# A change to a kernel

A Trainium2 kernel in raw Bass for eight cores. Each change is traced through the code before it is run; then its result is given, and at the end why.

## The inputs

From the reference program:

~~~python
D_MODEL = 1024
BATCH = 8
SEQ = 4096
DEPTH = 1
ATTN_WIDTH = D_MODEL // 2
HGRN_WIDTH = D_MODEL - ATTN_WIDTH
MIX_WIDTH = ATTN_WIDTH + HGRN_WIDTH
ATTN_HEAD_DIM = 64
ATTN_HEADS = ATTN_WIDTH // ATTN_HEAD_DIM
HGRN_EXPAND = 128
HGRN_HEADS = HGRN_WIDTH // HGRN_EXPAND
DILATED_PATTERNS = ((128, 1), (512, 4), (2048, 16))
ATTN_BLOCK = 128
ROPE_THETA = 500000.0
ROPE_DIMS = ATTN_HEAD_DIM // 4
HGRN_CHUNK = 64
NORM_EPS = 1e-6
IN_COLS = 4 * ATTN_WIDTH + 4 * HGRN_WIDTH
def setup_inputs(seed: int = 0) -> dict:
    key = jax.random.key(seed)
    ks = jax.random.split(key, 10)
    x = jax.random.normal(ks[0], (BATCH, SEQ, D_MODEL), jnp.float32)
    offset = jax.random.randint(ks[1], (BATCH, 1), 0, 4096, dtype=jnp.int32)
    positions = (offset + jnp.arange(SEQ, dtype=jnp.int32)[None, :]).astype(jnp.int32)
    w_in = jax.random.normal(ks[2], (DEPTH, D_MODEL, IN_COLS), jnp.float32) * D_MODEL ** -0.5
    w_out = jax.random.normal(ks[3], (DEPTH, MIX_WIDTH, D_MODEL), jnp.float32) * MIX_WIDTH ** -0.5
    mix_norm_w = 1.0 + 0.02 * jax.random.normal(ks[4], (DEPTH, D_MODEL), jnp.float32)
    attn_out_norm_w = 1.0 + 0.02 * jax.random.normal(ks[5], (DEPTH, ATTN_WIDTH), jnp.float32)
    hgrn_out_norm_w = 1.0 + 0.02 * jax.random.normal(ks[6], (DEPTH, HGRN_WIDTH), jnp.float32)
    hgrn_lb_raw = 0.1 * jax.random.normal(ks[7], (DEPTH + 1, HGRN_WIDTH), jnp.float32)
    final_norm_w = 1.0 + 0.02 * jax.random.normal(ks[8], (D_MODEL,), jnp.float32)
    return {"x": x, "positions": positions, "w_in": w_in, "w_out": w_out,
            "mix_norm_w": mix_norm_w, "attn_out_norm_w": attn_out_norm_w,
            "hgrn_out_norm_w": hgrn_out_norm_w, "hgrn_lb_raw": hgrn_lb_raw,
            "final_norm_w": final_norm_w}
~~~

## The kernel

This version passes the check below. Parts that the changes do not touch are left out, as marked.

~~~python
import contextlib
import numpy as np
import concourse.bass as bass
import concourse.mybir as mybir
from concourse.bass_utils import run_bass_kernel_spmd
F32 = mybir.dt.float32
BF16 = mybir.dt.bfloat16
I32 = mybir.dt.int32
AF = mybir.ActivationFunctionType
ALU = mybir.AluOpType
D = 1024
EPS = 1e-6
ROPE_THETA = 500000.0
PATTERNS = (1, 4, 16)
TWO_PI = 2.0 * np.pi
def _split_2pi():
    c1 = 6.28125
    r = TWO_PI - c1
    c2 = np.float32(r)
    c2 = (c2.view(np.uint32) & np.uint32(0xFFFFF000)).view(np.float32)
    c3 = np.float32(r - float(c2))
    return float(c1), float(c2), float(c3)
C_G = 0
C_AW = 8
C_HW = 12
C_LB0 = 16
C_LB1 = 20
C_INVF = 24
C_SGN = 25
C_HPI = 26
C_EPS = 27
C_ONE = 28
C_IDENT = 32
C_PERM = 160
C_AMASK = 288
C_M2 = 544
C_RST = 672
NCST = 1184
def _const_table():
# ... lines 40 to 60 left out
    am = np.concatenate([(q >= k), (q <= k)], axis=1).astype(np.float32)
    c[:, C_AMASK:C_AMASK + 256] = am
    s = np.arange(128)[:, None]
    t = np.arange(128)[None, :]
# ... lines 65 to 71 left out
def build(S=4096):
    NST = S // 512
    nc = bass.Bass("TRN2", target_bir_lowering=False)
    x_d = nc.dram_tensor("x", [S, D], F32, kind="ExternalInput").ap()
    pos_d = nc.dram_tensor("pos", [128, S], I32, kind="ExternalInput").ap()
    win_d = nc.dram_tensor("w_in", [D, 4096], F32, kind="ExternalInput").ap()
    wout_d = nc.dram_tensor("w_out", [D, D], F32, kind="ExternalInput").ap()
    cst_d = nc.dram_tensor("cst", [128, NCST], F32, kind="ExternalInput").ap()
    fnw_d = nc.dram_tensor("fnw", [128, D], F32, kind="ExternalInput").ap()
    out_d = nc.dram_tensor("out", [S, D], F32, kind="ExternalOutput").ap()
    hnT_d = nc.dram_tensor("hnT_scr", [NST, 128, 8 * 512], BF16, kind="Internal").ap()
    sg_d = nc.dram_tensor("sg_scr", [4, 128, S], BF16, kind="Internal").ap()
    v_d = nc.dram_tensor("v_scr", [S, 768], BF16, kind="Internal").ap()
# ... lines 85 to 91 left out
    with stack:
        def sem(name):
            return stack.enter_context(nc.semaphore(name))
        def pool_of(st_):
            def sb(name, shape, dt):
                return st_.enter_context(nc.sbuf_tensor(name, list(shape), dt))
            def ps(name, shape, dt):
                return st_.enter_context(nc.psum_tensor(name, list(shape), dt))
            return sb, ps
        sb, _ = pool_of(stack)
        CST = sb("CST", [128, NCST], F32)
# ... lines 103 to 108 left out
        tmp4b = sb("tmp4b", [128, 4], F32)
        eps_ap = CST[:, C_EPS:C_EPS + 1]
        hs = contextlib.ExitStack()
        sb, ps = pool_of(hs)
        WH = sb("WH", [128, 8, 2048], BF16)
# ... lines 114 to 121 left out
        TH = sb("TH", [128, 4, 512], F32)
        QS = sb("QS", [128, 4, 512], F32)
        SG = sb("SG", [128, 4, 512], BF16)
        Vt = sb("Vt", [128, 4, 512], BF16)
        KK = sb("KK", [128, 4, 512], F32)
        CUM = sb("CUM", [128, 4, 512], F32)
        E2 = sb("E2", [128, 4, 512], F32)
        qdec = sb("qdec", [128, 4, 512], BF16)
        kinvb = sb("kinvb", [128, 4, 512], BF16)
        kend = sb("kend", [128, 4, 512], BF16)
        kendT = sb("kendT", [128, 4, 4, 128], BF16)
        attm = sb("attm", [128, 4, 512], BF16)
        stS = [sb(f"stS{i}", [128, 8, 128], F32) for i in range(3)]
        stC = sb("stC", [128, 4, 128], F32)
        stB = [sb(f"stB{i}", [128, 8, 128], BF16) for i in range(3)]
        SQ = sb("SQ", [128, 512], BF16)
        LNR = sb("LNR", [128, 512], F32)
        Rr = sb("Rr", [128, 512], F32)
        Y1 = sb("Y1", [128, 512], F32)
        yh = sb("yh", [128, 4, 512], BF16)
        ptr = ps("ptr", [128, 1024], BF16)
        pp = [ps(f"pp{i}", [128, 512], F32) for i in range(2)]
        pa = ps("pa", [128, 512], F32)
        pkv = [ps(f"pkv{i}", [128, 4, 128], F32) for i in range(2)]
        po = [ps(f"po{i}", [128, 512], F32) for i in range(2)]
        RING = [("pp0", pp[0]), ("pp1", pp[1]), ("pa", pa), ("po0", po[0]), ("po1", po[1])]
        TRB = [("ptr", ptr[:]),
               ("pkv0", pkv[0].bitcast(BF16)[:].rearrange("p a b -> p (a b)")),
               ("pkv1", pkv[1].bitcast(BF16)[:].rearrange("p a b -> p (a b)")),
               ("pp0", pp[0].bitcast(BF16)[:])]
        wstg = [CUM[:].rearrange("p h t -> p (h t)"), E2[:].rearrange("p h t -> p (h t)")]
        hs.close()
        sb, _ = pool_of(stack)
        qT = sb("qT", [128, 4, S], BF16)
        ab = contextlib.ExitStack()
        sb, _ = pool_of(ab)
        kT = sb("kT", [128, 4, S], BF16)
        as_ = contextlib.ExitStack()
        sb, ps = pool_of(as_)
        WA = sb("WA", [128, 8, 2048], BF16)
        wsta = [sb(f"wsta{i}", [128, 1024], F32) for i in range(2)]
        permb = sb("permb", [128, 128], BF16)
        hnTa = [sb(f"hnTa{i}", [128, 8, 512], BF16) for i in range(2)]
        posi = sb("posi", [128, 512], I32)
        posf = sb("posf", [128, 512], F32)
        ang = sb("ang", [128, 512], F32)
        ki = sb("ki", [128, 512], I32)
        kf = sb("kf", [128, 512], F32)
        r1 = sb("r1", [128, 512], F32)
        r2 = sb("r2", [128, 512], F32)
        aab = sb("aab", [128, 512], F32)
        COS = [sb(f"COS{i}", [128, 512], F32) for i in range(2)]
        SIN = [sb(f"SIN{i}", [128, 512], F32) for i in range(2)]
        Qb = [sb(f"Qb{i}", [128, 512], BF16) for i in range(2)]
        T1 = [sb(f"T1{i}", [128, 512], F32) for i in range(2)]
        T2 = [sb(f"T2{i}", [128, 512], F32) for i in range(2)]
        sgt = [sb(f"sgt{i}", [128, 512], BF16) for i in range(2)]
        vst = [sb(f"vst{i}", [128, 4, 192], BF16) for i in range(2)]
        ppa = [ps(f"ppa{i}", [128, 512], F32) for i in range(6)]
        pqa = [ps(f"pqa{i}", [128, 512], F32) for i in range(2)]
        as_.close()
        LAG = 2
        bs = contextlib.ExitStack()
        sb, ps = pool_of(bs)
        acc = sb("acc16", [128, 2, S], F32)
        accF = [sb(f"accF{i}", [128, 2, 512], F32) for i in range(2)]
        maskb = sb("maskb", [128, 2, 2, 256], BF16)
        VW = {d: sb(f"VW{d}", [128, 32, 192], BF16) for d in PATTERNS}
        P16 = [sb(f"P16_{i}", [128, 2, 512], BF16) for i in range(4)]
        P4 = [sb(f"P4_{i}", [128, 2, 512], BF16) for i in range(4)]
        P1 = [sb(f"P1_{i}", [128, 2, 512], BF16) for i in range(4)]
        scx = sb("scx", [128, 2], F32)
        SQX = sb("SQX", [128, 512], BF16)
        SQY = sb("SQY", [128, 512], BF16)
        LNRb = sb("LNRb", [128, 512], F32)
        Rrb = sb("Rrb", [128, 512], F32)
        Y1b = sb("Y1b", [128, 512], F32)
        sgl = [sb(f"sgl{i}", [128, 512], BF16) for i in range(2)]
        psc = [ps(f"psc{i}", [128, 2, 512], F32) for i in range(2)]
        pO = [ps(f"pO{i}", [128, 2, 512], F32) for i in range(2)]
        mask2 = maskb[:].rearrange("p h k q -> p h (k q)")
        bs.close()
        ab.close()
        cs = contextlib.ExitStack()
        sb, ps = pool_of(cs)
        WOa = sb("WOa", [128, 4, 1024], BF16)
        wstc = [sb(f"wstc{i}", [128, 1024], F32) for i in range(2)]
        fnw = sb("fnw_sb", [128, D], F32)
        zt = [sb(f"zt{i}", [128, 4, 1024], F32) for i in range(2)]
        junkc = sb("junkc", [128, 1024], BF16)
        ssc = sb("ssc", [128, 4], F32)
        lnrc = sb("lnr4c", [128, 4], F32)
        rstdc = sb("rstdc", [128, 4], F32)
        pc = [ps(f"pc{i}", [128, 512], F32) for i in range(8)]
        cs.close()
        s_cst = sem("cst")
        s_con = sem("con")
        s_tmp4 = sem("tmp4")
        s_tmp4b = sem("tmp4b")
        s_end = {k: sem("end_" + k) for k in ("pe", "act", "dve", "pool")}
        s_wst = [sem(f"wst{i}") for i in range(2)]
        s_WH = sem("WH")
        s_xt = [sem(f"xt{i}") for i in range(2)]
        s_ss = sem("ss")
        s_lnr = sem("lnr")
        s_rstd = sem("rstd")
        s_hn = sem("hn")
        s_tr = sem("tr")
        s_hnT = sem("hnT")
        s_hnTo = sem("hnTo")
        s_pj = sem("pj")
        s_TH = sem("TH")
        s_Ff = sem("Ff")
        s_KK = sem("KK")
        s_QS = sem("QS")
        s_SG = sem("SG")
        s_LF = sem("LF")
        s_CUM = sem("CUM")
        s_E1 = sem("E1")
        s_E2 = sem("E2")
        s_Vt = sem("Vt")
        s_qdec = sem("qdec")
        s_KINV = sem("KINV")
        s_kinvb = sem("kinvb")
        s_kend = sem("kend")
        s_kt = sem("kt")
        s_kendT = sem("kendT")
        s_pa = sem("pa")
        s_attm = sem("attm")
        s_stC0 = sem("stC0")
        s_pkv = sem("pkv")
        s_st = sem("st")
        s_stB = sem("stB")
        s_po = sem("po")
        s_SQ = sem("SQ")
        s_sum = sem("sum")
        s_LNR = sem("LNR")
        s_Rr = sem("Rr")
        s_Y1 = sem("Y1")
        s_yh = sem("yh")
        s_xadd = sem("xadd")
        s_part = [sem(f"part{i}") for i in range(2)]
        s_wsta = [sem(f"wsta{i}") for i in range(2)]
        s_WA = sem("WA")
        s_hnTa = [sem(f"hnTa{i}") for i in range(2)]
        s_posi = sem("posi")
        s_tab = sem("tab")
        s_cos = sem("cos")
        s_pja = sem("pja")
        s_Qb = sem("Qb")
        s_pqa = sem("pqa")
        s_T1 = sem("T1")
        s_T2 = sem("T2")
        s_qk = sem("qk")
        s_vone = sem("vone")
        s_vst = sem("vst")
        s_vo = [sem(f"vo{i}") for i in range(2)]
        s_sgt = sem("sgt")
        s_sgo = [sem(f"sgo{i}") for i in range(2)]
        s_mkb = sem("mkb")
        s_scx = sem("scx")
        s_VW = {d: sem(f"VW{d}") for d in PATTERNS}
        s_sc = sem("sc")
        s_exp = sem("exp")
        s_msk = sem("msk")
        s_pv = sem("pv")
        s_ev = sem("ev")
        s_sgl = [sem(f"sgl{i}") for i in range(2)]
        s_SQY = sem("SQY")
        s_pU = sem("pU")
        s_LNRb = sem("LNRb")
        s_Rrb = sem("Rrb")
        s_Y1b = sem("Y1b")
        s_yT = sem("yT")
        s_fnw = sem("fnw")
        s_wstc = [sem(f"wstc{i}") for i in range(2)]
        s_WOa = sem("WOa")
        s_zt = [sem(f"zt{i}") for i in range(2)]
        s_pc = sem("pc")
        s_zadd = sem("zadd")
        s_ssc = sem("ssc")
        s_lnrc = sem("lnrc")
        s_rstdc = sem("rstdc")
        s_zn = sem("zn")
        s_out = [sem(f"out{i}") for i in range(2)]
        def stage_wait(e, n, me):
            for k in ("pe", "act", "dve", "pool"):
                if k != me:
                    e.wait_ge(s_end[k], n)
        def u_pj(st, u):
            return st * 24 + u
        def sp_h(e):
            e.dma_start(out=CST[:], in_=cst_d).then_inc(s_cst, 16)
            for dc in range(8):
                if dc >= 2:
                    e.wait_ge(s_WH, dc - 1)
                e.dma_start(out=wstg[dc % 2], in_=win_v[dc][:, 2048:4096]).then_inc(s_wst[dc % 2], 16)
            for h in H4:
                e.wait_ge(s_WH, 8 + h - 1)
                e.dma_start(out=wstg[h % 2][:, 0:1024], in_=wout_v[4 + h]).then_inc(s_wst[h % 2], 16)
            for st in range(2):
                e.dma_start(out=xt[st][:], in_=x_v[st]).then_inc(s_xt[st], 16)
            e.wait_ge(s_hnT, 4)
            e.dma_start(out=hnT_d[0], in_=hnT[:].rearrange("p c t -> p (c t)")).then_inc(s_hnTo, 16)
            for st in range(NST):
                b = st % 2
                if st + 1 < NST:
                    e.wait_ge(s_hnT, 4 * (st + 2))
                    e.dma_start(out=hnT_d[st + 1], in_=hnT[:].rearrange("p c t -> p (c t)")).then_inc(s_hnTo, 16)
                e.wait_ge(s_xadd, 8 * (st + 1))
                e.dma_start(out=out_v[st], in_=xt[b][:]).then_inc(s_part[b], 16)
                if st + 2 < NST:
                    e.wait_ge(s_part[b], 16 * (st // 2 + 1))
                    e.dma_start(out=xt[b][:], in_=x_v[st + 2]).then_inc(s_xt[b], 16)
        def pe_h(e):
            free = {}
            def bank(name):
                if name in free:
                    e.wait_ge(*free[name])
            def mm_proj(u, st, lhs, rhs, evicted):
                name, t = RING[u_pj(st, u) % 5]
                bank(name)
                free[name] = evicted
                for dc in range(8):
                    ins = e.matmul(out=t[:], lhsT=lhs(dc), rhs=rhs(dc), start=(dc == 0), stop=(dc == 7))
                ins.then_inc(s_pj, 1)
            def x_tr(st, j):
                name, t = TRB[j]
                e.wait_ge(s_hn, 4 * st + j + 1)
                bank(name)
                free[name] = (s_hnT, 4 * st + j + 1)
                for dc in range(8):
                    ins = e.transpose(out=t[:, dc * 128:(dc + 1) * 128], in_=hn[:, j, dc * 128:(dc + 1) * 128], identity=identb[:])
                ins.then_inc(s_tr, 1)
            def stage1(st, h):
                i = st * 4 + h
# ... lines 358 to 361 left out
                for j in H4:
                    js = slice(j * 128, (j + 1) * 128)
                    ins = e.matmul(out=pa[:, js], lhsT=kinvb[:, h, js], rhs=qdec[:, h, js], start=(j == 0), stop=(j == 3))
                ins.then_inc(s_pa, 1)
                e.wait_ge(s_kendT, 2 * st + h // 2 + 1)
                e.wait_ge(s_Vt, 4 * (st + 1))
# ... lines 368 to 370 left out
                for c in range(8):
                    j, r0 = c // 2, (c % 2) * 64
                    ins = e.matmul(out=pkv[c % 2][:, c // 2, :], lhsT=kendT[r0:r0 + 64, h, j, :], rhs=Vt[r0:r0 + 64, j, h * 128:(h + 1) * 128], start=True, stop=True)
                    if c >= 6:
                        ins.then_inc(s_pkv, 1)
            def stage2(st, h):
                i = st * 4 + h
# ... lines 378 to 382 left out
                for c in range(8):
                    j = c // 2
                    if c % 2 == 0:
                        e.matmul(out=pob[:, j * 128:(j + 1) * 128], lhsT=Vt[:, j, h * 128:(h + 1) * 128], rhs=attm[:, h, j * 128:(j + 1) * 128], start=(c == 0), stop=False)
                    ins = e.matmul(out=pob[:, c * 64:(c + 1) * 64], lhsT=stB[sbuf][:, c, :], rhs=qdec[:, h, c * 64:(c + 1) * 64], start=False, stop=(c == 7))
                ins.then_inc(s_po, 1)
                e.wait_ge(s_SQ, i + 1)
                bank("pp1")
# ... lines 391 to 396 left out
            for st in range(NST):
# ... lines 398 to 406 left out
                for rnd in range(2):
                    name, t = TRB[rnd]
                    bank(name)
                    free[name] = (s_kendT, 2 * st + rnd + 1)
                    for hh in range(2):
                        h = rnd * 2 + hh
                        e.wait_ge(s_kend, 4 * st + h + 1)
                        for j in H4:
                            col = (hh * 4 + j) * 128
                            ins = e.transpose(out=t[:, col:col + 128], in_=kend[:, h, j * 128:(j + 1) * 128], identity=identb[:])
                    ins.then_inc(s_kt, 1)
                if st + 1 < NST:
                    for j in H4:
# ... lines 420 to 429 left out
                for j in H4:
                    for dh in range(2):
# ... lines 432 to 435 left out
                        for h in H4:
                            ins = e.matmul(out=t[:], lhsT=yh[:, h, j * 128:(j + 1) * 128], rhs=WOh[:, h, dh * 512:(dh + 1) * 512], start=(h == 0), stop=(h == 3))
                        ins.then_inc(s_pj, 1)
            e.wait_ge(s_xadd, 8 * NST)
            e.wait_ge(s_SQ, 4 * NST)
            e.nop().then_inc(s_end["pe"], 1)
        def act_h(e):
            def x_rstd(st):
                e.wait_ge(s_ss, 4 * (st + 1))
                e.activation(out=lnr4[:], in_=ss[:], func=AF.Ln, scale=1.0 / D, bias=eps_ap).then_inc(s_lnr, 1)
                e.wait_ge(s_lnr, st + 1)
                if st:
                    e.wait_ge(s_hn, 4 * st)
                e.activation(out=rstd[:], in_=lnr4[:], func=AF.Exp, scale=-0.5).then_inc(s_rstd, 1)
            def x_evict(st, j):
                e.wait_ge(s_tr, 4 * st + j + 1)
                if st:
                    e.wait_ge(s_pj, u_pj(st - 1, 15) + 1)
                    e.wait_ge(s_hnTo, 16 * st)
                e.activation(out=hnT[:, :, j * 128:(j + 1) * 128], in_=TRB[j][1].rearrange("p (c t) -> p c t", t=128), func=AF.Copy).then_inc(s_hnT, 1)
            def proj_of(st, u):
                e.wait_ge(s_pj, u_pj(st, u) + 1)
                return RING[u_pj(st, u) % 5][1]
            def stage1(st, h):
                i, sbuf = st * 4 + h, h % 3
                if st:
                    e.wait_ge(s_st, 8 * (i - 4) + 8)
                else:
                    e.wait_ge(s_stC0, 1)
                if i >= 3:
                    e.wait_ge(s_po, (st * 4 + h - 3 if h >= 3 else 4 * st - 4 + (3 if h == 0 else h)) + 1)
                e.activation(out=stB[sbuf][:, 0, :], in_=stC[:, h, :], func=AF.Copy).then_inc(s_stB, 1)
                e.wait_ge(s_st, 8 * i + 7)
                e.activation(out=stB[sbuf][:, 1:8, :], in_=stS[sbuf][:, 1:8, :], func=AF.Copy).then_inc(s_stB, 1)
            def stage2(st, h):
                i = st * 4 + h
                e.wait_ge(s_po, i + 1)
                if i:
                    e.wait_ge(s_sum, i)
                e.activation(out=SQ[:], in_=po[h % 2][:], func=AF.Square).then_inc(s_SQ, 1)
                e.wait_ge(s_sum, i + 1)
                e.activation(out=LNR[:], in_=pp[1][:], func=AF.Ln, scale=1.0 / 128, bias=eps_ap).then_inc(s_LNR, 1)
                e.wait_ge(s_LNR, i + 1)
                if i:
                    e.wait_ge(s_Y1, i)
                e.activation(out=Rr[:], in_=LNR[:], func=AF.Exp, scale=-0.5).then_inc(s_Rr, 1)
# ... lines 482 to 527 left out
        def dve_h(e):
            def x_norm(st):
# ... lines 530 to 533 left out
                for j in H4:
                    if st or j:
                        e.wait_ge(s_ss, 4 * st + j)
                    e.scalar_tensor_tensor(out=junk[:], in0=xt[b][:, j, :], scalar=1.0, in1=xt[b][:, j, :], op0=ALU.mult, op1=ALU.mult, accum_out=ss[:, j:j + 1]).then_inc(s_ss, 1)
                e.wait_ge(s_rstd, st + 1)
                for j in H4:
                    if st:
                        e.wait_ge(s_tr, 4 * st - 4 + j + 1)
                    e.tensor_scalar(out=hn[:, j, :], in0=xt[b][:, j, :], scalar1=rstd[:, j:j + 1], scalar2=None, op0=ALU.mult).then_inc(s_hn, 1)
            def stage1(st, h):
                i, sbuf = st * 4 + h, h % 3
                e.wait_ge(s_pa, i + 1)
                e.tensor_tensor(out=attm[:, h, :], in0=pa[:], in1=m2b[:].rearrange("p c t -> p (c t)"), op=ALU.mult).then_inc(s_attm, 1)
                if i >= 3:
                    e.wait_ge(s_stB, 2 * (st * 4 + h - 3 if h >= 3 else 4 * st - 4 + (3 if h == 0 else h)) + 2)
                for c in range(8):
# ... lines 550 to 558 left out
                    if c == 7:
                        e.wait_ge(s_stB, 2 * i + 1)
                    e.scalar_tensor_tensor(out=dst, in0=src, scalar=TH[:, h, c * 64 + 63:c * 64 + 64], in1=pkv[c % 2][:, c // 2, :], op0=ALU.mult, op1=ALU.add).then_inc(s_st, 1)
            def stage2(st, h):
                i = st * 4 + h
                e.wait_ge(s_Rr, i + 1)
                if i:
                    e.wait_ge(s_yh, i)
                e.scalar_tensor_tensor(out=Y1[:], in0=po[h % 2][:], scalar=CST[:, C_HW + h:C_HW + h + 1], in1=Rr[:], op0=ALU.mult, op1=ALU.mult).then_inc(s_Y1, 1)
                e.wait_ge(s_Y1, i + 1)
                if st:
                    e.wait_ge(s_pj, u_pj(st - 1, 23) + 1)
                e.tensor_tensor(out=yh[:, h, :], in0=Y1[:], in1=SG[:, h, :], op=ALU.mult).then_inc(s_yh, 1)
            e.wait_ge(s_cst, 16)
            e.tensor_copy(out=identb[:], in_=CST[:, C_IDENT:C_IDENT + 128])
            e.memset(ap=onesb[:], constant=1.0)
            for r in H4:
                ins = e.tensor_copy(out=m2b[:, r, :], in_=CST[:, C_M2:C_M2 + 128])
            ins.then_inc(s_con, 1)
            e.tensor_tensor(out=tmp4[:], in0=CST[:, C_LB0:C_LB0 + 4], in1=CST[:, C_LB1:C_LB1 + 4], op=ALU.subtract).then_inc(s_tmp4, 1)
            e.wait_ge(s_tmp4b, 1)
            e.tensor_scalar(out=lbA[:], in0=tmp4b[:], scalar1=-0.25, scalar2=0.25, op0=ALU.mult, op1=ALU.add)
            e.tensor_scalar(out=lbB[:], in0=tmp4b[:], scalar1=0.25, scalar2=0.75, op0=ALU.mult, op1=ALU.add).then_inc(s_con, 1)
            for dc in range(8):
                e.wait_ge(s_wst[dc % 2], 16 * (dc // 2 + 1))
                e.tensor_scalar(out=WH[:, dc, :], in0=wstg[dc % 2], scalar1=CST[:, C_G + dc:C_G + dc + 1], scalar2=None, op0=ALU.mult).then_inc(s_WH, 1)
            for h in H4:
                e.wait_ge(s_wst[h % 2], 16 * (4 + h // 2 + 1))
# ... lines 587 to 589 left out
            for st in range(NST):
                b = st % 2
                for h in H4:
                    i = st * 4 + h
                    e.wait_ge(s_TH, i + 1)
                    e.tensor_scalar(out=TH[:, h, :], in0=TH[:, h, :], scalar1=lbA[:, h:h + 1], scalar2=lbB[:, h:h + 1], op0=ALU.mult, op1=ALU.add).then_inc(s_Ff, 1)
                    e.wait_ge(s_Ff, i + 1)
                    if st:
                        e.wait_ge(s_KINV, i - 3)
                    e.tensor_scalar(out=KK[:, h, :], in0=TH[:, h, :], scalar1=-1.0, scalar2=1.0, op0=ALU.mult, op1=ALU.add).then_inc(s_KK, 1)
                if st + 1 < NST:
                    x_norm(st + 1)
                for h in H4:
                    i = st * 4 + h
                    e.wait_ge(s_LF, i + 1)
                    if st:
                        e.wait_ge(s_E2, i - 3)
                    e.tensor_tensor_scan(out=CUM[:, h, :], data0=CST[:, C_RST:C_RST + 512], data1=TH[:, h, :], initial=0.0, op0=ALU.mult, op1=ALU.add).then_inc(s_CUM, 1)
                for j in H4:
                    i = st * 4 + j
# ... lines 610 to 614 left out
                    e.wait_ge(s_QS, i + 1)
                    e.tensor_tensor(out=qdec[:, j, :], in0=QS[:, j, :], in1=TH[:, j, :], op=ALU.mult).then_inc(s_qdec, 1)
                    e.wait_ge(s_E2, i + 1)
                    e.wait_ge(s_KK, i + 1)
                    e.tensor_tensor(out=E2[:, j, :], in0=KK[:, j, :], in1=E2[:, j, :], op=ALU.mult).then_inc(s_KINV, 1)
                for h in H4:
                    i = st * 4 + h
# ... lines 622 to 626 left out
                    if st:
                        e.wait_ge(s_kt, 2 * st)
                    e.tensor_tensor(out=kend[:, h, :].rearrange("p (c t) -> p c t", t=64), in0=E2[:, h, :].rearrange("p (c t) -> p c t", t=64), in1=cd_bc, op=ALU.mult).then_inc(s_kend, 1)
                stage1(st, 0)
                stage1(st, 1)
# ... lines 632 to 645 left out
        def pool_h(e):
            e.memset(ap=stC[:], constant=0.0).then_inc(s_stC0, 1)
            e.wait_ge(s_stC0, 1)
            e.nop().then_inc(s_end["pool"], 1)
# ... lines 650 to 660 left out
            def load(st):
                if st >= 2:
                    e.wait_ge(s_pja, 16 * (st - 1))
                e.dma_start(out=hnTa[st % 2][:].rearrange("p c t -> p (c t)"), in_=hnT_d[st]).then_inc(s_hnTa[st % 2], 16)
            def load_pos(st):
                if st:
                    e.wait_ge(s_tab, 9 * st - 8)
                e.dma_start(out=posi[:], in_=pos_d[:, st * 512:(st + 1) * 512]).then_inc(s_posi, 16)
# ... lines 669 to 682 left out
        def pe_a(e):
            stage_wait(e, 1, "pe")
            free = {}
            def proj(st, u, evicted):
# ... lines 687 to 691 left out
                for dc in range(8):
                    if 8 <= u < 12:
                        j = u - 8
                        ins = e.matmul(out=ppa[i][:], lhsT=hnTa[st % 2][:, dc, j * 128:(j + 1) * 128], rhs=WA[:, dc, 1024:1536], start=(dc == 0), stop=(dc == 7))
                    else:
                        ins = e.matmul(out=ppa[i][:], lhsT=WA[:, dc, col0:col0 + 128], rhs=hnTa[st % 2][:, dc, :], start=(dc == 0), stop=(dc == 7))
                ins.then_inc(s_pja, 1)
            def rot(st, u):
                n = st * 8 + u
                e.wait_ge(s_Qb, n + 1)
                if n >= 2:
                    e.wait_ge(s_T2, n - 1)
                e.matmul(out=pqa[n % 2][:], lhsT=permb[:], rhs=Qb[n % 2][:], start=True, stop=True).then_inc(s_pqa, 1)
# ... lines 705 to 715 left out
        def act_a(e):
            stage_wait(e, 1, "act")
            def tables(st):
                if st >= 2:
                    e.wait_ge(s_T1, 8 * (st - 1))
                    e.wait_ge(s_T2, 8 * (st - 1))
                e.wait_ge(s_tab, 9 * st + 9)
                e.activation(out=COS[st % 2][:], in_=aab[:], func=AF.Sin, scale=-1.0, bias=CST[:, C_HPI:C_HPI + 1]).then_inc(s_cos, 1)
                e.activation(out=SIN[st % 2][:], in_=r2[:], func=AF.Sin, scale=CST[:, C_SGN:C_SGN + 1]).then_inc(s_cos, 1)
            tables(0)
            for st in range(NST):
# ... lines 727 to 752 left out
        def dve_a(e):
            stage_wait(e, 1, "dve")
            e.tensor_copy(out=permb[:], in_=CST[:, C_PERM:C_PERM + 128])
            for dc in range(8):
                for hf in range(2):
                    e.wait_ge(s_wsta[hf], 16 * (dc + 1))
                    e.tensor_scalar(out=WA[:, dc, hf * 1024:(hf + 1) * 1024], in0=wsta[hf][:], scalar1=CST[:, C_G + dc:C_G + dc + 1], scalar2=None, op0=ALU.mult).then_inc(s_WA, 1)
            def tables(st):
                n = 9 * st
# ... lines 762 to 765 left out
                e.wait_ge(s_tab, n + 1)
                e.tensor_scalar(out=ang[:], in0=posf[:], scalar1=CST[:, C_INVF:C_INVF + 1], scalar2=None, op0=ALU.mult).then_inc(s_tab, 1)
                e.wait_ge(s_tab, n + 2)
                e.tensor_scalar(out=ki[:], in0=ang[:], scalar1=float(1.0 / TWO_PI), scalar2=None, op0=ALU.mult).then_inc(s_tab, 1)
                e.wait_ge(s_tab, n + 3)
                e.tensor_copy(out=kf[:], in_=ki[:]).then_inc(s_tab, 1)
                e.wait_ge(s_tab, n + 4)
                e.scalar_tensor_tensor(out=r1[:], in0=kf[:], scalar=-c1, in1=ang[:], op0=ALU.mult, op1=ALU.add).then_inc(s_tab, 1)
                e.wait_ge(s_tab, n + 5)
                e.scalar_tensor_tensor(out=r2[:], in0=kf[:], scalar=-c2, in1=r1[:], op0=ALU.mult, op1=ALU.add).then_inc(s_tab, 1)
                e.wait_ge(s_tab, n + 6)
                e.scalar_tensor_tensor(out=r1[:], in0=kf[:], scalar=-c3, in1=r2[:], op0=ALU.mult, op1=ALU.add).then_inc(s_tab, 1)
                e.wait_ge(s_tab, n + 7)
                e.tensor_scalar(out=r2[:], in0=r1[:], scalar1=float(np.pi), scalar2=float(-np.pi), op0=ALU.min, op1=ALU.max).then_inc(s_tab, 1)
                e.wait_ge(s_tab, n + 8)
                e.scalar_tensor_tensor(out=aab[:], in0=r2[:], scalar=-1.0, in1=r2[:], op0=ALU.mult, op1=ALU.max).then_inc(s_tab, 1)
            def rot(st, u):
                n = st * 8 + u
                e.wait_ge(s_Qb, n + 1)
                e.wait_ge(s_cos, 2 * st + 2)
                if n >= 2:
                    e.wait_ge(s_qk, n - 1)
                e.tensor_tensor(out=T1[n % 2][:], in0=Qb[n % 2][:], in1=COS[st % 2][:], op=ALU.mult).then_inc(s_T1, 1)
                e.wait_ge(s_pqa, n + 1)
                e.tensor_tensor(out=T2[n % 2][:], in0=pqa[n % 2][:], in1=SIN[st % 2][:], op=ALU.mult).then_inc(s_T2, 1)
            tables(0)
            for st in range(NST):
# ... lines 793 to 812 left out
        UPC = 16 + 4 * NST
        NU = 4 * UPC
        NSUM = 4 * NST
        def tok(d, r, j, nb=1):
            s0 = r + d * 128 * j
            return slice(s0, s0 + d * (128 * nb - 1) + 1, d)
        def split(g):
            c, v = divmod(g, UPC)
            if v < 16:
                return c, 16, v, 0
            return c, (4 if (v - 16) % 4 < 2 else 1), (v - 16) // 4, (v - 16) % 2
        def key_blocks(g):
            c, d, n, k = split(g)
            if d == 16:
                return [(tok(16, n, b), tok(16, n, b, 2 - b), 2 - b) for b in range(2)]
            if d == 4:
                nb = 2 if n + 1 < NST else 1
                return [(tok(4, 2 * k + b, n), tok(4, 2 * k + b, n, nb), nb) for b in range(2)]
            res = []
            for b in range(2):
                j = 4 * n + 2 * k + b
                nb = 2 if j + 1 < 4 * NST else 1
                res.append((tok(1, 0, j), tok(1, 0, j, nb), nb))
            return res
        def cols_of(t, g):
            nb0, nb1 = [b[2] for b in key_blocks(g)]
            if nb0 == 1:
                return t[:].rearrange("p h (k q) -> p h k q", k=2)[:, :, :, 0:128]
            return t[:, :, 0:256 + nb1 * 128]
        def prob(g):
            c, d, n, k = split(g)
            if d == 16:
                return P16[n % 4]
            return (P4 if d == 4 else P1)[(n % 2) * 2 + k]
        def last_value(g):
            c, d, n, k = split(g)
            if d == 4 and n + 1 < NST:
                return g + 4
            if d == 1 and k == 1 and n + 1 < NST:
                return g + 3
            return g
        prob_prev = {}
        seen = {}
        for g in range(NU):
            p = prob(g)
            prob_prev[g] = seen.get(p.name)
            seen[p.name] = g
        def pieces(g):
            c, d, n, k = split(g)
            res = []
            if d == 16:
                base = (n % 2) * 256
                res.append((g, 0, 256, slice(base, base + 256), 16, 2 * n))
                res.append((g, 256, 128, slice(base + 128, base + 256), 16, 2 * n + 1))
            elif d == 4:
                for b in range(2):
# ... lines 869 to 882 left out
        GPC = 8 + NST
        def group_of(g):
            c, d, n, k = split(g)
            return c * GPC + (n // 2 if d == 16 else 8 + n)
        def opens_group(g):
            return g == 0 or group_of(g - 1) != group_of(g)
        def closes_group(g):
            return g + 1 == NU or group_of(g + 1) != group_of(g)
        def last_unit(c, st):
            return c * UPC + 16 + 4 * st + 3
        def sums_at(step, lag):
            g = step - lag
            if 0 <= g < NU and g % UPC >= 16 and g % UPC % 4 == 3:
                return [(g // UPC) * NST + (g % UPC - 16) // 4]
            return []
        ADD_LAG, SQ_LAG, SUM_LAG, Y_LAG = LAG + 1, LAG + 2, LAG + 3, LAG + 5
        NSTEP = NU + Y_LAG
        ring_of_unit, ring_of_sum, ring_free = {}, {}, {}
        n_ring = 0
        for step in range(NSTEP):
            if step < NU:
                ring_of_unit[step] = n_ring
                ring_free[n_ring] = (s_exp, step + 1)
                n_ring += 1
            for n in sums_at(step, SUM_LAG):
                ring_of_sum[n] = n_ring
                ring_free[n_ring] = (s_LNRb, n + 1)
                n_ring += 1
        def sp_b(e):
            def load_values(c, d):
                src = v_d.rearrange("(j p r) f -> p r j f", r=d, p=128)[:, :, :, c * 192:(c + 1) * 192]
                dst = VW[d][:].rearrange("p (r j) f -> p r j f", r=d)
                for r in range(d):
                    e.dma_start(out=dst[:, r], in_=src[:, r]).then_inc(s_VW[d], 16)
# ... lines 917 to 935 left out
        def pe_b(e):
            stage_wait(e, 2, "pe")
            def scores(g):
                c = split(g)[0]
                rg = ring_of_unit[g]
                if rg >= 2:
                    e.wait_ge(*ring_free[rg - 2])
                t = psc[rg % 2]
                for kb, (ks, qs, nb) in enumerate(key_blocks(g)):
                    for hh in range(2):
                        hp = slice(hh * 64, (hh + 1) * 64)
                        ins = e.matmul(out=t[:, hh, kb * 256:kb * 256 + nb * 128], lhsT=kT[hp, c, ks], rhs=qT[hp, c, qs], start=True, stop=True)
                ins.then_inc(s_sc, 1)
            def values(g):
                c, d, n, k = split(g)
                G = group_of(g)
                first = opens_group(g)
                if first and G >= 2:
                    e.wait_ge(s_ev, G - 1)
                e.wait_ge(s_VW[d], 16 * d * (c + 1))
                e.wait_ge(s_msk, g + 1)
                todo = pieces(g)
                for n_, (gp, col, w, oc, dd, blk) in enumerate(todo):
                    for hh in range(2):
                        ins = e.matmul(out=pO[G % 2][:, hh, oc], lhsT=VW[dd][:, blk, hh * 64:hh * 64 + 128], rhs=prob(gp)[:, hh, col:col + w], start=first and n_ == 0, stop=closes_group(g) and n_ + 1 == len(todo), skip_group_check=True)
                ins.then_inc(s_pv, 1)
            def norm_sums(n):
                rg = ring_of_sum[n]
                e.wait_ge(*ring_free[rg - 2])
                e.wait_ge(s_SQY, 2 * n + 2)
                t = psc[rg % 2][:, 0, :]
                e.matmul(out=t[0:64], lhsT=onesb[:, 0:64], rhs=SQX[:], start=True, stop=True)
                e.matmul(out=t[64:128], lhsT=onesb[:, 0:64], rhs=SQY[:], start=True, stop=True).then_inc(s_pU, 1)
            for step in range(NSTEP):
                if step < NU:
                    scores(step)
                if 0 <= step - LAG < NU:
                    values(step - LAG)
                for n in sums_at(step, SUM_LAG):
                    norm_sums(n)
            e.wait_ge(s_LNRb, NSUM)
            e.nop().then_inc(s_end["pe"], 1)
        def act_b(e):
            stage_wait(e, 2, "act")
            def unit(g):
                e.wait_ge(s_sc, g + 1)
                if prob_prev[g] is not None:
                    e.wait_ge(s_pv, last_value(prob_prev[g]) + 1)
                e.activation(out=cols_of(prob(g), g), in_=cols_of(psc[ring_of_unit[g] % 2], g), func=AF.Exp, scale=0.125).then_inc(s_exp, 1)
            def squares(n):
                c, st = divmod(n, NST)
                e.wait_ge(s_ev, c * GPC + 8 + st + 1)
                if n:
                    e.wait_ge(s_pU, n)
                else:
                    e.wait_ge(s_scx, 4)
                e.activation(out=SQX[:], in_=accF[n % 2][:, 0, :], func=AF.Square, scale=scx[:, 0:1]).then_inc(s_SQY, 1)
                e.activation(out=SQY[:], in_=accF[n % 2][:, 1, :], func=AF.Square, scale=scx[:, 1:2]).then_inc(s_SQY, 1)
            def rsqrt(n):
                e.wait_ge(s_pU, n + 1)
                if n:
                    e.wait_ge(s_Rrb, n)
                e.activation(out=LNRb[:], in_=psc[ring_of_sum[n] % 2][:, 0, :], func=AF.Ln, scale=1.0 / 64).then_inc(s_LNRb, 1)
                e.wait_ge(s_LNRb, n + 1)
                if n:
                    e.wait_ge(s_Y1b, 2 * n)
                e.activation(out=Rrb[:], in_=LNRb[:], func=AF.Exp, scale=-0.5).then_inc(s_Rrb, 1)
            for step in range(NSTEP):
                if step < NU:
                    unit(step)
                for n in sums_at(step, SQ_LAG):
                    squares(n)
                for n in sums_at(step, SUM_LAG):
                    rsqrt(n)
            e.wait_ge(s_Rrb, NSUM)
            e.nop().then_inc(s_end["act"], 1)
        def dve_b(e):
            stage_wait(e, 2, "dve")
            for hh in range(2):
                for kb in range(2):
                    ins = e.tensor_copy(out=maskb[:, hh, kb, :], in_=CST[:, C_AMASK:C_AMASK + 256])
            ins.then_inc(s_mkb, 1)
            e.wait_ge(s_mkb, 1)
            def mask(g):
                e.wait_ge(s_exp, g + 1)
                t = cols_of(prob(g), g)
                e.tensor_tensor(out=t, in0=t, in1=cols_of(maskb[:].rearrange("p h k q -> p h (k q)"), g), op=ALU.mult).then_inc(s_msk, 1)
            def evict(g):
                c, d, n, k = split(g)
                G = group_of(g)
                e.wait_ge(s_pv, g + 1)
                if d == 16:
                    if c:
                        e.wait_ge(s_ev, c * GPC)
                    dst = acc[:].rearrange("p h (i r) -> p h r i", r=16)[:, :, n - 1:n + 1, :]
                    e.tensor_copy(out=dst, in_=pO[G % 2][:].rearrange("p h (r i) -> p h r i", r=2)).then_inc(s_ev, 1)
                else:
                    m = c * NST + n
                    e.wait_ge(s_ev, c * GPC + 8)
                    if m >= 2:
                        e.wait_ge(s_Y1b, 2 * m - 2)
                    e.tensor_tensor(out=accF[m % 2][:], in0=pO[G % 2][:], in1=acc[:, :, n * 512:(n + 1) * 512], op=ALU.add).then_inc(s_ev, 1)
            def scale(n):
                c = n // NST
                e.wait_ge(s_Rrb, n + 1)
                if n:
                    e.wait_ge(s_yT, n)
                for hh in range(2):
                    hp = slice(hh * 64, (hh + 1) * 64)
                    e.scalar_tensor_tensor(out=Y1b[hp, :], in0=accF[n % 2][hp, hh, :], scalar=CST[hp, C_AW + c:C_AW + c + 1], in1=Rrb[hp, :], op0=ALU.mult, op1=ALU.mult).then_inc(s_Y1b, 1)
            for step in range(NSTEP + 1):
                if step < NU:
                    mask(step)
                g = step - ADD_LAG
                if 0 <= g < NU and closes_group(g):
                    evict(g)
                for n in sums_at(step, Y_LAG):
                    scale(n)
            e.wait_ge(s_Y1b, 2 * NSUM)
            e.nop().then_inc(s_end["dve"], 1)
        def pool_b(e):
            stage_wait(e, 2, "pool")
            se = float(np.sqrt(EPS))
            for n, (half, col, val) in enumerate(((0, 0, 1.0), (64, 0, se), (0, 1, se), (64, 1, 1.0))):
                if n:
                    e.wait_ge(s_scx, n)
                e.memset(ap=scx[half:half + 64, col:col + 1], constant=val).then_inc(s_scx, 1)
            for n in range(NSUM):
                c, st = divmod(n, NST)
                e.wait_ge(s_Y1b, 2 * n + 2)
                e.wait_ge(s_sgl[n % 2], 16 * (n // 2 + 1))
                e.tensor_tensor(out=qT[:, c, st * 512:(st + 1) * 512], in0=Y1b[:], in1=sgl[n % 2][:], op=ALU.mult).then_inc(s_yT, 1)
            e.wait_ge(s_yT, NSUM)
            e.nop().then_inc(s_end["pool"], 1)
        def sp_c(e):
            stage_wait(e, 3, "sp")
            e.dma_start(out=fnw[:], in_=fnw_d).then_inc(s_fnw, 16)
            for c in H4:
                if c >= 2:
                    e.wait_ge(s_WOa, c - 1)
                e.dma_start(out=wstc[c % 2][:], in_=wout_v[c]).then_inc(s_wstc[c % 2], 16)
            def load(st):
                b = st % 2
                if st >= 2:
                    e.wait_ge(s_out[b], 16 * (st // 2))
                e.dma_start(out=zt[b][:], in_=out_v[st]).then_inc(s_zt[b], 16)
            load(0)
            for st in range(NST):
                if st + 1 < NST:
                    load(st + 1)
                e.wait_ge(s_zn, 4 * (st + 1))
                e.dma_start(out=out_v[st], in_=zt[st % 2][:]).then_inc(s_out[st % 2], 16)
            for b in range(2):
                e.wait_ge(s_out[b], 16 * ((NST - b + 1) // 2))
        def pe_c(e):
            stage_wait(e, 3, "pe")
            e.wait_ge(s_WOa, 4)
            for st in range(NST):
                for j in H4:
                    for dh in range(2):
                        n = st * 8 + j * 2 + dh
                        if n >= 8:
                            e.wait_ge(s_zadd, n - 7)
                        for c in H4:
                            ins = e.matmul(out=pc[n % 8][:], lhsT=qT[:, c, st * 512 + j * 128:st * 512 + (j + 1) * 128], rhs=WOa[:, c, dh * 512:(dh + 1) * 512], start=(c == 0), stop=(c == 3))
                        ins.then_inc(s_pc, 1)
        def act_c(e):
            stage_wait(e, 3, "act")
            for st in range(NST):
                if st:
                    e.wait_ge(s_lnrc, st)
                for j in H4:
                    e.wait_ge(s_zadd, st * 8 + j * 2 + 2)
                    if st or j:
                        e.wait_ge(s_ssc, 4 * st + j)
                    e.activation(out=junkc[:], in_=zt[st % 2][:, j, :], func=AF.Square, accum_out=ssc[:, j:j + 1]).then_inc(s_ssc, 1)
                e.wait_ge(s_ssc, 4 * (st + 1))
                e.activation(out=lnrc[:], in_=ssc[:], func=AF.Ln, scale=1.0 / D, bias=eps_ap).then_inc(s_lnrc, 1)
                e.wait_ge(s_lnrc, st + 1)
                if st:
                    e.wait_ge(s_zn, 4 * st)
                e.activation(out=rstdc[:], in_=lnrc[:], func=AF.Exp, scale=-0.5).then_inc(s_rstdc, 1)
        def dve_c(e):
            stage_wait(e, 3, "dve")
            for c in H4:
                e.wait_ge(s_wstc[c % 2], 16 * (c // 2 + 1))
                e.tensor_copy(out=WOa[:, c, :], in_=wstc[c % 2][:]).then_inc(s_WOa, 1)
            for st in range(NST):
                z = zt[st % 2]
                e.wait_ge(s_zt[st % 2], 16 * (st // 2 + 1))
                for j in H4:
                    for dh in range(2):
                        n = st * 8 + j * 2 + dh
# ... lines 1129 to 1134 left out
                for j in H4:
                    e.wait_ge(s_zadd, st * 8 + j * 2 + 2)
                    e.scalar_tensor_tensor(out=z[:, j, :], in0=z[:, j, :], scalar=rstdc[:, j:j + 1], in1=fnw[:], op0=ALU.mult, op1=ALU.mult).then_inc(s_zn, 1)
        with nc.Block() as block:
            @block.tensor
            def _(e):
                pe_h(e)
                pe_a(e)
                pe_b(e)
                pe_c(e)
            @block.scalar
            def _(e):
                act_h(e)
                act_a(e)
                act_b(e)
                act_c(e)
            @block.vector
            def _(e):
                dve_h(e)
                dve_a(e)
                dve_b(e)
                dve_c(e)
            @block.gpsimd
            def _(e):
                pool_h(e)
                pool_a(e)
                pool_b(e)
            @block.sync
            def _(e):
                sp_h(e)
                sp_a(e)
                sp_b(e)
                sp_c(e)
    return nc
def prep_core_inputs(inputs, b, S=4096):
# ... lines 1170 to 1185 left out
_NC_CACHE = {}
def kernel(x, positions, w_in, w_out, mix_norm_w, attn_out_norm_w, hgrn_out_norm_w, hgrn_lb_raw, final_norm_w):
    inputs = dict(x=x, positions=positions, w_in=w_in, w_out=w_out, mix_norm_w=mix_norm_w,
                  attn_out_norm_w=attn_out_norm_w, hgrn_out_norm_w=hgrn_out_norm_w,
                  hgrn_lb_raw=hgrn_lb_raw, final_norm_w=final_norm_w)
    B, S, _ = np.asarray(x).shape
    if S not in _NC_CACHE:
        _NC_CACHE[S] = build(S)
    nc = _NC_CACHE[S]
    in_maps = [prep_core_inputs(inputs, b, S) for b in range(B)]
    res = run_bass_kernel_spmd(nc, in_maps, core_ids=list(range(B)))
    return np.stack([np.asarray(r["out"], np.float32) for r in res.results], axis=0)
~~~

## The check

Each version is built for the chip and then run in the instruction-level simulator with its race detector on. The run must end, and the outputs must be finite and agree with the reference within bounds. A version can fail by a data race, a semaphore race, a deadlock, NaN or inf, wrong values, a read of memory that it has not written, or a refusal by the build. The simulator fills memory that was never written with NaN and refuses most reads of bytes that still belong to an earlier tile.

## Change 1, to the kernel above

~~~diff
--- before.py
+++ after.py
@@ -185,7 +185,6 @@
         sb, ps = pool_of(bs)
         acc = sb("acc16", [128, 2, S], F32)
         accF = [sb(f"accF{i}", [128, 2, 512], F32) for i in range(2)]
-        maskb = sb("maskb", [128, 2, 2, 256], BF16)
         VW = {d: sb(f"VW{d}", [128, 32, 192], BF16) for d in PATTERNS}
         P16 = [sb(f"P16_{i}", [128, 2, 512], BF16) for i in range(4)]
         P4 = [sb(f"P4_{i}", [128, 2, 512], BF16) for i in range(4)]
@@ -199,7 +198,6 @@
         sgl = [sb(f"sgl{i}", [128, 512], BF16) for i in range(2)]
         psc = [ps(f"psc{i}", [128, 2, 512], F32) for i in range(2)]
         pO = [ps(f"pO{i}", [128, 2, 512], F32) for i in range(2)]
-        mask2 = maskb[:].rearrange("p h k q -> p h (k q)")
         bs.close()
         ab.close()
         cs = contextlib.ExitStack()
@@ -278,7 +276,6 @@
         s_vo = [sem(f"vo{i}") for i in range(2)]
         s_sgt = sem("sgt")
         s_sgo = [sem(f"sgo{i}") for i in range(2)]
-        s_mkb = sem("mkb")
         s_scx = sem("scx")
         s_VW = {d: sem(f"VW{d}") for d in PATTERNS}
         s_sc = sem("sc")
@@ -1011,15 +1008,6 @@
             e.nop().then_inc(s_end["act"], 1)
         def dve_b(e):
             stage_wait(e, 2, "dve")
-            for hh in range(2):
-                for kb in range(2):
-                    ins = e.tensor_copy(out=maskb[:, hh, kb, :], in_=CST[:, C_AMASK:C_AMASK + 256])
-            ins.then_inc(s_mkb, 1)
-            e.wait_ge(s_mkb, 1)
-            def mask(g):
-                e.wait_ge(s_exp, g + 1)
-                t = cols_of(prob(g), g)
-                e.tensor_tensor(out=t, in0=t, in1=cols_of(maskb[:].rearrange("p h k q -> p h (k q)"), g), op=ALU.mult).then_inc(s_msk, 1)
             def evict(g):
                 c, d, n, k = split(g)
                 G = group_of(g)
@@ -1044,8 +1032,6 @@
                     hp = slice(hh * 64, (hh + 1) * 64)
                     e.scalar_tensor_tensor(out=Y1b[hp, :], in0=accF[n % 2][hp, hh, :], scalar=CST[hp, C_AW + c:C_AW + c + 1], in1=Rrb[hp, :], op0=ALU.mult, op1=ALU.mult).then_inc(s_Y1b, 1)
             for step in range(NSTEP + 1):
-                if step < NU:
-                    mask(step)
                 g = step - ADD_LAG
                 if 0 <= g < NU and closes_group(g):
                     evict(g)
@@ -1060,11 +1046,26 @@
                 if n:
                     e.wait_ge(s_scx, n)
                 e.memset(ap=scx[half:half + 64, col:col + 1], constant=val).then_inc(s_scx, 1)
-            for n in range(NSUM):
+            def mask(g):
+                nb0, nb1 = [b[2] for b in key_blocks(g)]
+                t = prob(g)[:].rearrange("p h (k s q) -> p h k s q", k=2, s=2)
+                same, after = t[:, :, :, 0, :], t[:, :, 0:nb0 + nb1 - 2, 1, :]
+                e.wait_ge(s_exp, g + 1)
+                ins = e.affine_select(out=same, in_=same, pattern=[[0, 2], [0, 2], [1, 128]], compare_op=ALU.is_ge, fill=0.0, base=0, channel_multiplier=-1)
+                if nb0 == 2:
+                    ins = e.affine_select(out=after, in_=after, pattern=[[0, 2], [0, nb1], [-1, 128]], compare_op=ALU.is_ge, fill=0.0, base=0, channel_multiplier=1)
+                ins.then_inc(s_msk, 1)
+            def gate(n):
                 c, st = divmod(n, NST)
                 e.wait_ge(s_Y1b, 2 * n + 2)
                 e.wait_ge(s_sgl[n % 2], 16 * (n // 2 + 1))
                 e.tensor_tensor(out=qT[:, c, st * 512:(st + 1) * 512], in0=Y1b[:], in1=sgl[n % 2][:], op=ALU.mult).then_inc(s_yT, 1)
+            e.wait_ge(s_scx, 4)
+            for step in range(NSTEP + 2):
+                if step < NU:
+                    mask(step)
+                for n in sums_at(step, Y_LAG + 1):
+                    gate(n)
             e.wait_ge(s_yT, NSUM)
             e.nop().then_inc(s_end["pool"], 1)
         def sp_c(e):
~~~

### Trace

1. The diff, hunk by hunk.
- Hunk 1 removes the SBUF tensor `maskb` ([128,2,2,256] BF16, 2 KiB a partition); later buffers of pool `bs` move down.
- Hunk 2 removes the view `mask2`.
- Hunk 3 removes the semaphore `s_mkb`.
- Hunk 4 removes from `dve_b` the four copies, the wait on `s_mkb` and the function `mask`.
- Hunk 5 removes `mask(step)` from the DVE step loop.
- Hunk 6 adds to `pool_b` a `mask(g)` of one or two `affine_select` instructions on the P tiles (`s_exp` waited, `s_msk` incremented), wraps the gate as `gate(n)`, adds `wait_ge(s_scx, 4)`, and runs both in a loop of `NSTEP + 2` steps.

2. Hunks 1 to 3. Are the removed names still used? The printed uses of `maskb`, `s_mkb` and `mask2` were the declarations and the DVE block, all removed. Part of `sp_b` is left out. The shifted buffers hold no aliasing by name, and the printed engines of phase b begin with `stage_wait(e, 2, ...)`; the start of `sp_b`'s loads is not printed. SBUF use shrinks, so there is no space question.

3. Values of the mask. The old table had `(q >= k)` in the first 128 columns and `(q <= k)` in the next, with k the partition. The first select tests q - k >= 0 (`[1, 128]`, `channel_multiplier=-1`), which is the same set. The second tests k - q >= 0, also the same. Kept elements were multiplied by 1.0 and dropped ones by 0.0; now they are kept or filled with 0.0. The values agree.

4. Shapes, with NST = 8. A P tile is [128,2,512]; `(k s q)` with k=2, s=2 gives q=128, so block kb starts at kb*256.
- d=16: nb is (2,1). `same` is columns 0:128 and 256:384; `after` is `0:1`, columns 128:256, pattern `[[0,2],[0,1],[-1,128]]`. Exp wrote 0:384. All covered.
- d=4, n=0: nb is (2,2). `after` is `0:2`, columns 128:256 and 384:512; exp wrote 0:512.
- d=4, n=7: nb is (1,1). `same` is 0:128 and 256:384, exactly what `cols_of` let exp write. `after` becomes `0:0`.
- d=1, n=7, k=1: j=30 gives 2, j=31 gives 1; as for d=16.
No unwritten column is touched, so stale or NaN bytes are not read.

5. The `0:0` slice. `after` is formed before `if nb0 == 2`, so an empty access pattern is built for d=4, n=7, but no instruction receives it. Does the builder object to an empty view? No printed line tells, and the Trainium skill does not say. It remains a small build risk.

6. Legality on GpSimd. Operands are BF16 tiles in SBUF, partition plus three free dimensions, and the pattern has three entries of matching counts. The Trainium skill's GPSIMD page bars PSUM, and no PSUM operand is present. Partition steps come from dim 0 alone.

7. Does `s_msk` cover both selects? Only the last increments. Trainium skill (GPSIMD reference): consecutive Pool instructions are no barrier between cores, and core k starts N+1 when it finishes its share of N. Both selects span 128 partitions, so every core serves both. The second completes when all eight cores are done with it and its write stream is drained, and each core took its share of the first earlier. The page's hazard is a read of another core's partitions; here each select reads only its own partitions, and the two touch disjoint columns.
By the same argument successive `s_msk` increments come in order: mask(g+1) cannot finish on all cores before mask(g) has. The four `scx` memsets differ, because halves 0:64 and 64:128 go to different cores; they keep their `wait_ge(s_scx, n)`. How the race detector orders Pool completions is not printed, so some doubt stays.

8. Data order on P tiles. ACT writes in `unit(g)`, Pool waits `s_exp >= g+1`, PE `values(g)` waits `s_msk >= g+1`. For reuse, ACT waits `s_pv >= last_value(prob_prev[g]) + 1`. The values of the previous tenant came after its mask, so Pool's last write precedes the new exp. Closed by that wait.

9. Waits lost on DVE. DVE formerly met `s_exp` each step. `evict` still waits `s_pv >= g+1` for pO, `s_ev >= c*GPC + 8` for acc, and `s_Y1b >= 2*m - 2` for accF. The last implies Rrb, pU and the squares of m-2, so ACT's reads of accF are behind it. `scale(n)` waits `s_Rrb` and `s_yT >= n`. None of these leaned on the mask.

10. Gate: its waits are unchanged. Its write to `qT[:, c, st*512:...]` follows Y1b, Rrb, pU and thus `norm_sums(n)`, issued after the scores of the tile's last unit; those scores were consumed through exp and values before the evict that feeds the squares. Later units of that c read queries from st+1 on. The line `e.wait_ge(s_Y1b, 2 * n + 2)` still closes it.

11. Deadlock: Pool now puts gates between masks. UPC = 48, NU = 192, LAG = 2, so Y_LAG = 7 and NSTEP = 199.
- First trip: the first sum follows unit 19; `gate(0)` is at Pool step 27, after mask(27). It waits for `scale(0)` at DVE step 26, which needs `rsqrt(0)` at ACT step 24, after unit(24). PE reaches `norm_sums(0)` at step 24 after values(22), needing only mask(22).
- Does mask(27) need gate(0)? Exp(27) needs scores(27), after values(24), which opens the next group and waits on the evict of the group closed by unit 19, DVE step 22. That precedes `scale(0)` in DVE order. No cycle.
- Middle, sum n with closing unit g: mask(g+8) needs at most values(g+5), in the group opened at g+1, whose bank was freed by evict(g-4) at DVE step g-1. The scales before that reach n-3, needing gate n-4 at Pool step g-8. All earlier.
- `scale(n)` waits `s_yT >= n`, gate n-1 at Pool step g+4, needing only masks to g+4.
- Between two channels no sums arise for 16 units, so gates only thin out.
- Last: unit 191, gate at step 199; the loop runs to 200. All 32 gates run, and `wait_ge(s_yT, NSUM)` is met.

12. The added `s_scx >= 4` is met by the four memsets just before it. The sgl refill lines of `sp_b` are left out; gates keep their order and increments, so their count stays right.

13. Weighing. The riskiest new access is the in-place select on the P tiles by GpSimd, read by PE; `e.wait_ge(s_msk, g + 1)` closes it, with step 7's completion argument for the first select. The remaining doubts are the empty slice of step 5 and the detector's treatment of Pool completion. No printed line yields a fault, so a pass is forecast.

Verdict before the run: it passes the check (chance of passing: 75 in 100).

### Result

The version passed the check. It also gave the right result on a Trainium2 chip.

## Why change 1 passed

A near version failed with a data race:

~~~text
RaceCondition: Serialization hazard (Pool instruction with Q7 core 0 writing SBUF partitions 64-79 then Pool instruction with Q7 core 4 writing SBUF partitions 64-79): the earlier instruction is Pool instruction #75 and engine Pool is only synchronized with Pool instructions through #74 when the current instruction issues; two Q7 cores both reading, or both writing, the same 16 SBUF partitions at the same time can corrupt data and hang the Pool engine (seen on trn2 hardware). Make the Pool engine wait for the earlier instruction's completion before it issues the current one.
Earlier instruction:
[cut]
~~~

From that version to this one:

~~~diff
--- before.py
+++ after.py
@@ -1061,4 +1061,5 @@
                 e.wait_ge(s_sgl[n % 2], 16 * (n // 2 + 1))
                 e.tensor_tensor(out=qT[:, c, st * 512:(st + 1) * 512], in0=Y1b[:], in1=sgl[n % 2][:], op=ALU.mult).then_inc(s_yT, 1)
+            e.wait_ge(s_scx, 4)
             for step in range(NSTEP + 2):
                 if step < NU:
~~~

The easiest place to break is the handoff on Pool from the last `scx` memset to `mask(0)`. Settled fact: Q7 cores are counted from the operand's start partition. The fourth memset starts at partition 64, so core 0 writes 64-79; `mask(0)` starts at 0, so core 4 writes 64-79.

The message states the rule: two cores writing the same 16 partitions need Pool to wait for the earlier instruction's completion. The memset loop's waits reach only `s_scx` 3, and `mask(0)` waits only `s_exp >= 1`, a chain that does not pass through `scx`. The added `e.wait_ge(s_scx, 4)` closes the gap. Without it the near version raced. Instruction #75 is the fourth memset: of the memsets that start at partition 64 it is the only one left unwaited, and the line that repaired the version waits on its count. "Through #74" matches a Pool that had waited for the third.

Before the change the memsets were already there, but Pool's next instruction was the gate. It waited on `s_Y1b`, behind the Rrb chain and `squares(0)`, where ACT waits `s_scx >= 4`. Moving the masks to Pool removed that protection. The selects and gates start at partition 0, so they share one core map.

The trace in hindsight. The forecast was right, but the deciding risk was missed: step 13 named the select-to-PE handoff, and step 12 only found the added wait satisfiable.

Step 7 is false in "halves 0:64 and 64:128 go to different cores": both use cores 0-3, counted from the start partition.

Step 11 is false in "in the group opened at g+1" and "evict(g-4) at DVE step g-1": within a channel `values(g+5)` opens the next group, whose bank `evict(g)` frees at step g+3. Scales before it reach n-2, needing gate n-3, not n-4, at Pool step g-4. The step also leaves out `rsqrt(n)`, which ACT runs at step g+5, before unit(g+8): its `s_Y1b >= 2 * n` needs scale(n-1) and so gate n-2, at Pool step g. Both gates are still before mask(g+8), so there is still no cycle.

The result settles the doubts on the empty slice and on the detector's view of the selects. Steps 2 and 12 touched left-out `sp_b` lines.

To carry over. When work moves onto Pool, compare the start partitions of its instructions with those of the earlier Pool instructions that Pool has not waited for: if two differ and the same 16 partitions fall to two cores, both reading or both writing them, look for a wait on the earlier one's completion.
